# A change to a kernel

A Trainium2 kernel in Tile. Each change is traced through the code before it is run; then its result is given, and at the end why.

## The inputs

From the reference program:

~~~python
D_MODEL = 1024
BATCH = 1
SEQ = 1024
DEPTH = 2
CTX_LEN = 256
GRID_W = 64
EPS = 1e-6
SSD_HEADS = 16
SSD_HEAD_DIM = 64
SSD_WIDTH = SSD_HEADS * SSD_HEAD_DIM
SSD_GROUPS = 2
SSD_STATE = 128
SSD_CONV = 5
SSD_CHUNK = 128
SSD_XBC = SSD_WIDTH + 2 * SSD_GROUPS * SSD_STATE
DT_MIN = 0.001
DT_MAX = 0.1
ATT_HEADS = 8
ATT_KV_HEADS = 2
ATT_HEAD_DIM = 64
ATT_WIDTH = ATT_HEADS * ATT_HEAD_DIM
ATT_KV_WIDTH = ATT_KV_HEADS * ATT_HEAD_DIM
WINDOW = 128
ATT_BLOCK = 128
ROPE_BASE = 10000.0
CONV_WIDTH = 512
CONV_KERNEL = 31
MIX_WIDTH = SSD_WIDTH + ATT_WIDTH + CONV_WIDTH
IN_SIZES = (SSD_XBC, SSD_WIDTH, 2 * SSD_HEADS, ATT_WIDTH, ATT_KV_WIDTH, ATT_KV_WIDTH, ATT_WIDTH, 2 * CONV_WIDTH, CONV_WIDTH)
IN_WIDTH = sum(IN_SIZES)
kernel_name = 'hybrid_ssd_swa_conformer_prefix_block'
_drawn_inputs = setup_inputs
def setup_inputs(seed: int = 0) -> dict:
    key = jax.random.key(seed)
    ks = jax.random.split(key, 24)
    f32 = jnp.float32
    def nrm(k, shape, s):
        return jax.random.normal(k, shape, f32) * s
    u = jax.random.uniform(ks[10], (DEPTH, 2, SSD_HEADS), f32)
    dt0 = jnp.exp(u * (math.log(DT_MAX) - math.log(DT_MIN)) + math.log(DT_MIN))
    return {
        'x': nrm(ks[0], (BATCH, SEQ, D_MODEL), 1.0),
        'c': nrm(ks[1], (BATCH, D_MODEL), 1.0),
        'ctx': nrm(ks[2], (BATCH, CTX_LEN, D_MODEL), 1.0),
        'c_ctx': nrm(ks[3], (D_MODEL,), 1.0),
        'w_mod': nrm(ks[4], (DEPTH, D_MODEL, 3 * D_MODEL), 0.5 * D_MODEL ** -0.5),
        'b_mod': nrm(ks[5], (DEPTH, 3 * D_MODEL), 0.02),
        'norm_w': 1.0 + nrm(ks[6], (DEPTH, D_MODEL), 0.02),
        'w_in': nrm(ks[7], (DEPTH, D_MODEL, IN_WIDTH), D_MODEL ** -0.5),
        'ssd_conv_w': nrm(ks[8], (DEPTH, SSD_CONV, SSD_XBC), SSD_CONV ** -0.5),
        'ssd_conv_b': nrm(ks[9], (DEPTH, SSD_XBC), 0.02),
        'ssd_dt_bias': dt0 + jnp.log(-jnp.expm1(-dt0)),
        'ssd_a_log': jnp.log(jax.random.uniform(ks[11], (DEPTH, 2, SSD_HEADS), f32, 1.0, 16.0)),
        'ssd_d': 1.0 + nrm(ks[12], (DEPTH, SSD_HEADS), 0.1),
        'ssd_norm_w': 1.0 + nrm(ks[13], (DEPTH, SSD_WIDTH), 0.02),
        'attn_sink': nrm(ks[14], (DEPTH, ATT_HEADS), 0.5),
        'conv_dw_w': nrm(ks[15], (DEPTH, CONV_KERNEL, CONV_WIDTH), CONV_KERNEL ** -0.5),
        'conv_dw_b': nrm(ks[16], (DEPTH, CONV_WIDTH), 0.02),
        'conv_ln_w': 1.0 + nrm(ks[17], (DEPTH, CONV_WIDTH), 0.02),
        'conv_ln_b': nrm(ks[18], (DEPTH, CONV_WIDTH), 0.02),
        'conv_pw_w': nrm(ks[19], (DEPTH, CONV_WIDTH, CONV_WIDTH), CONV_WIDTH ** -0.5),
        'conv_pw_b': nrm(ks[20], (DEPTH, CONV_WIDTH), 0.02),
        'w_out': nrm(ks[21], (DEPTH, MIX_WIDTH, D_MODEL), MIX_WIDTH ** -0.5),
        'final_norm_w': 1.0 + nrm(ks[22], (D_MODEL,), 0.02),
    }
def setup_inputs(seed=0):
    import zlib
    import numpy as np
    out = dict(_drawn_inputs(seed))
    spreads = {}
    factors = {'ctx': 4.62,
     'norm_w': 6.397,
     'ssd_conv_b': 6.573,
     'ssd_d': 5.122,
     'ssd_norm_w': 8.0,
     'attn_sink': 8.0,
     'conv_dw_b': 8.0,
     'conv_ln_w': 8.0,
     'conv_ln_b': 8.0,
     'conv_pw_b': 8.0,
     'final_norm_w': 2.815}
    for name, (base, spread) in spreads.items():
        noise = np.random.default_rng([zlib.crc32(name.encode()), seed]).standard_normal(out[name].shape)
        drawn = base * np.exp(spread * noise) if base else spread * noise
        out[name] = jnp.asarray(drawn.astype(out[name].dtype))
    for name, factor in factors.items():
        out[name] = (out[name] * factor).astype(out[name].dtype)
    return out
~~~

## The kernel

This version passes the check below. Parts that the changes do not touch are left out, as marked.

~~~python
from contextlib import ExitStack
import numpy as np
import concourse.bass as bass
import concourse.tile as tile
from concourse import mybir
from concourse.masks import make_identity
F32 = mybir.dt.float32
F32R = mybir.dt.float32r
BF16 = mybir.dt.bfloat16
I32 = mybir.dt.int32
AF = mybir.ActivationFunctionType
ALU = mybir.AluOpType
PSUM = bass.MemoryType.PSUM
DRAM = bass.MemoryType.DRAM
P = 128
DEPTH = 2
SEQ = 1024
CTX = 256
T = SEQ + CTX
NCH = T // P
D = 1024
KD = D // P
EPS = 1e-6
NEG = -3.0e38
C_X, C_B, C_C, C_Z, C_DT = 0, 1024, 1280, 1536, 2560
C_Q, C_K, C_V, C_AG = 2592, 3104, 3232, 3360
C_VAL, C_GT, C_CG = 3872, 4384, 4896
CTXB = (0, 256)
LATB = ((256, 512), (768, 512))
ALLB = (CTXB,) + LATB
R_BMOD, R_NW, R_CW, R_CB, R_SNW, R_DWB, R_LNW, R_LNB, R_PWB = 0, 24, 32, 92, 104, 112, 116, 120, 124
TCARGS = dict(schedule_with_timeline_sim=True)
RA = 1340
NW = 4
NR = 4
# ... lines 36 to 38 left out
def build(tc, A, out, stop=None, dbg=None):
# ... lines 40 to 42 left out
    def pool(name, bufs=1, space=None, stack=es, side=None):
# ... lines 44 to 52 left out
    hp = pool("hp", 8)
    wp = pool("wp", NW)
    dp = pool("dram", 1, DRAM)
    pj = pool("pj", 2, PSUM)
    def f32(ap):
        return ap.bitcast(F32)
    def f32r(ap):
        return ap.bitcast(F32R)
    def mm(o, l, r, start=True, stop=True):
        nc.tensor.matmul(o, l, r, start=start, stop=stop)
    def flat(ap):
        return ap.rearrange("p a b -> p (a b)")
    ident = cp.tile([P, P], F32, name="ident")
# ... lines 66 to 86 left out
    vec1, vec2, alog, dtb, dvec, sinkv, nsink = [], [], [], [], [], [], []
# ... lines 88 to 90 left out
    ystat = cp.tile([P, 2, NCH], F32, name="ystat")
    xTd = [dp.tile([P, KD, T], F32, name=f"xT{l}") for l in range(DEPTH)]
    oTd = [dp.tile([P, 16, T], F32, name=f"oT{l}") for l in range(DEPTH)]
# ... lines 94 to 105 left out
        for q, ps in zip(qs, ps_list):
# ... lines 107 to 119 left out
    def h_tiles(l):
        if l not in hcur:
            hcur[l] = ([hp.tile([P, T], F32R, tag="hA", name=f"hh{d}") for d in range(KD)],
                       [hp.tile([P, T], F32R, tag="hB", name=f"hl{d}") for d in range(KD)])
        return hcur[l]
    def norm_h(l, off, n, xs, r, np_, tag, **kw):
        hi, lo = h_tiles(l)
        ci = 1 if off < CTX else 0
        for d in range(KD):
            h = hi[d][:, off:off + n]
            t = np_.tile([P, 512], F32, tag=tag, name="hn", **kw)[:, 0:n]
            nc.vector.scalar_tensor_tensor(out=t, in0=xs[d], scalar=gmod[l][:, d, ci:ci + 1], in1=r, op0=ALU.mult, op1=ALU.mult)
            nc.scalar.activation(out=h, in_=t, func=AF.Identity, bias=shift(l, d, ci))
            nc.vector.scalar_tensor_tensor(out=lo[d][:, off:off + n], in0=t, scalar=shift(l, d, ci), in1=f32(h), op0=ALU.add, op1=ALU.subtract)
    def rsqrt(t, ms, count):
        y, x, a, b = (t[:, i, :] for i in range(4))
        nc.vector.tensor_scalar(out=x, in0=ms, scalar1=1.0 / count, scalar2=EPS, op0=ALU.mult, op1=ALU.add)
        nc.vector.tensor_scalar(out=y.bitcast(I32), in0=x.bitcast(I32), scalar1=-0.5, scalar2=1597463007.0, op0=ALU.mult, op1=ALU.add)
        for _ in range(4):
            nc.vector.scalar_tensor_tensor(out=a, in0=y, scalar=-0.5, in1=y, op0=ALU.mult, op1=ALU.mult)
            nc.vector.tensor_tensor(out=b, in0=a, in1=x, op=ALU.mult)
            nc.vector.scalar_tensor_tensor(out=y, in0=b, scalar=1.5, in1=y, op0=ALU.add, op1=ALU.mult)
        return y
    class SumSq:
        def __init__(self, np_, n, bufs=3):
            self.np_, self.n, self.acc, self.new, self.bufs = np_, n, None, None, bufs
        def add(self, ap):
            sq = self.np_.tile([P, 512], F32, tag="sq", name="sq", bufs=self.bufs)
            s = sq[:, 0:self.n]
            nc.scalar.activation(out=s, in_=ap, func=AF.Square)
            if self.acc is None:
                self.acc = s
                return
            if self.new is not None:
                nc.gpsimd.tensor_tensor(out=self.acc, in0=self.acc, in1=self.new, op=ALU.add)
            self.new = s
        def rsqrt(self, ps, count):
            nb = self.n // P
            nc.gpsimd.tensor_tensor(out=self.acc, in0=self.acc, in1=self.new, op=ALU.add)
            for i in range(nb):
# ... lines 160 to 167 stand in the diff
    with ExitStack() as st:
        ip = pool("init", 1, None, st)
# ... lines 170 to 173 left out
        nc.sync.dma_start(out=r3[0:8], in_=A["c"].rearrange("b (r p) -> (b r) p", p=P))
        nc.sync.dma_start(out=r3[8:16], in_=A["c_ctx"].rearrange("(r p) -> r p", p=P))
# ... lines 176 to 182 left out
        for part in (1, 0):
# ... lines 184 to 188 left out
        pt = tr()
# ... lines 190 to 197 left out
        def vectors(l):
# ... lines 199 to 213 left out
            pt = tr()
            nc.tensor.transpose(pt[:, 0:128], r1, ident)
            nc.tensor.transpose(pt[:, 128:252], r2, ident[0:124, 0:124])
            v1 = cp.tile([P, P], F32, name=f"vec1_{l}")
# ... lines 218 to 238 left out
        xraw = [hp.tile([P, T], F32, tag="hB", name=f"xr{d}") for d in range(KD)]
        hi, lo = h_tiles(0)
# ... lines 241 to 243 left out
        for off, n in ALLB:
# ... lines 245 to 249 left out
            rb = pj.tile([P, 512], F32, tag="pj", name="rb")
# ... lines 251 to 254 left out
            for d in range(KD):
                pt = tr()
                for i in range(n // P):
                    nc.tensor.transpose(pt[:, i * P:(i + 1) * P], xtok[off // P + i][:, d * P:(d + 1) * P], ident)
                per = D // n
# ... lines 260 to 266 left out
        for part in (1, 0):
# ... lines 268 to 276 left out
        for off, n in ALLB:
            ci = 1 if off < CTX else 0
            for d in range(KD):
                h, x = hi[d][:, off:off + n], xch[off, d]
                g = gmod[0][:, d, ci:ci + 1]
                nc.scalar.activation(out=h, in_=x, func=AF.Identity, scale=g, bias=shift(0, d, ci))
                if d % 2 or d == 6:
                    eng = nc.gpsimd if d % 2 else nc.vector
                    nc.vector.tensor_scalar(out=x, in0=x, scalar1=g, scalar2=shift(0, d, ci), op0=ALU.mult, op1=ALU.add)
                    eng.tensor_tensor(out=lo[d][:, off:off + n], in0=x, in1=f32(h), op=ALU.subtract)
                else:
# ... lines 288 to 293 stand in the diff
            hi = wp.tile([P, 4, P], F32R, tag="wh", name="wh")
# ... lines 295 to 301 stand in the diff
        units = []
        for u in range(2):
            def dmas(raw, u=u):
                o = 0
                for c0, w in cols:
                    nc.sync.dma_start(out=raw[:, :, o:o + w], in_=v[:, u * 4:u * 4 + 4, c0:c0 + w])
                    o += w
            units.append(split_unit(dmas, m))
        return units
    def load_wo(l, d):
        w = A["w_out"][l]
        c = slice(d * P, (d + 1) * P)
        v = w.rearrange("(k p) c -> p k c", p=P)
        units = []
        for u in range(4):
            def dmas(raw, u=u):
                if u == 2:
                    for g in range(2):
                        r0 = 1024 + g * 256
                        nc.sync.dma_start(out=raw[g * 64:(g + 1) * 64, :, :], in_=w[r0:r0 + 256, c].rearrange("(r p) c -> p r c", p=64))
                else:
                    nc.sync.dma_start(out=raw, in_=v[:, u * 4:u * 4 + 4, c])
            units.append(split_unit(dmas))
        return units
    def gemm1(units, rh, rl, n, m=P, order=None):
        ps = pj.tile([P, 512], F32, tag="pj", name="pj")
        o = ps[0:m, 0:n]
        ks = order or list(range(len(units) * 4))
        for k in ks:
            wh, wl = units[k // 4]
            h, w_ = rh(k), wh[:, k % 4, 0:m]
            mm(o, w_, h, start=(k == ks[0]), stop=False)
            mm(o, w_, rl(k), start=False, stop=False)
            mm(o, wl[:, k % 4, 0:m], h, start=False, stop=(k == ks[-1]))
        return o
    def gemm(l, units, blocks, use, m=P):
# ... lines 338 to 343 stand in the diff
        def tick(self):
            if not self.todo and self.prev is None:
                return
            ps = pj.tile([P, 512], F32, tag="pj", name="pm")
            if self.prev is not None:
                l, m, mr = self.prev
                self.prev = None
                mm(ps[:, 256:258], mr, sel2)
                nc.scalar.activation(out=modT[l][:, m, :], in_=ps[:, 256:258], func=AF.Identity, bias=vec1[l][:, R_BMOD + m:R_BMOD + m + 1])
                if m == 15:
                    scale_vec(l)
            if self.todo:
                l, m = self.todo.pop(0)
                us = []
                for u in range(2):
                    with tc.high_priority(WAHEAD):
                        t = wp.tile([P, 4, P], F32, tag="wr", name="wm", bufs=NR)
                        nc.sync.dma_start(out=t, in_=A["w_mod"][l].rearrange("(k p) c -> p k c", p=P)[:, u * 4:u * 4 + 4, m * P:(m + 1) * P])
                    us.append(t)
                for k in range(KD):
                    j = k % 4
                    mm(ps[32 * j:32 * j + 32, 0:P], sc32[:, k, :], us[k // 4][:, k % 4, :], start=(k < 4), stop=(k >= 4))
                mr = self.mp.tile([P, P], F32, tag="mr", name="mr", bufs=2)
                nc.scalar.activation(out=mr, in_=ps[:, 0:P], func=AF.Copy)
                self.prev = (l, m, mr)
    def ssd_section(l, last):
        v1 = vec1[l]
        gblocks = LATB if last else ALLB
        with ExitStack() as st:
            sp = pool(f"sd{l}", 1, None, st)
            pp = pool(f"sdp{l}", 1, PSUM, st)
# ... lines 375 to 387 stand in the diff
                nc.tensor.transpose(pdt[:, c * 32:(c + 1) * 32], dtr[0:32, c * P:(c + 1) * P], ident[0:32, 0:32])
            def d1(name, keep=False, dt_=F32):
# ... lines 390 to 441 left out
            for g in range(2):
# ... lines 443 to 445 left out
                for c0, t in ((0, cs), (48, ld)):
# ... lines 447 to 451 left out
                    nc.vector.tensor_tensor(out=q[2], in0=x, in1=q[1], op=ALU.subtract)
                nc.gpsimd.memset(qq[:, :, 96:P], -1.0)
                lt = sp.tile([P, T], BF16, tag=f"L{g}", name="L")
                for b0 in range(0, NCH, 4):
                    nb = min(4, NCH - b0)
                    pr = pp.tile([P, 1024], BF16, tag="sm", name="pr", bufs=3)
                    for c in range(b0, b0 + nb):
                        nc.tensor.transpose(pr[:, (c - b0) * P:(c - b0 + 1) * P], qq[:, c, :], identb)
                    nc.scalar.activation(out=lt[:, b0 * P:(b0 + nb) * P], in_=pr[:, 0:nb * P], func=AF.Copy)
# ... lines 461 to 488 stand in the diff
                gl = ra("gl")
                nc.gpsimd.memset(gl[:, 0:15], 0.0)
                nc.gpsimd.memset(gl[:, 271:301], 0.0)
                nc.gpsimd.memset(gl[:, 1325:1340], 0.0)
                hi, lo = hcur[l]
                for off, n in gblocks:
                    h, lw = (lambda k: hi[k][:, off:off + n]), (lambda k: lo[k][:, off:off + n])
                    sg = sp.tile([P, 512], F32, tag="sz", name="sg", bufs=3)
                    nc.scalar.activation(out=sg[:, 0:n], in_=gemm1(wg, h, lw, n), func=AF.Tanh, scale=0.5)
# ... lines 498 to 500 left out
                def taps():
                    for off, n in gblocks:
                        u0 = off if off < CTX else off + 30
                        u = sp.tile([P, 512], F32, tag="u", name="u", bufs=2)[:, 0:n]
                        nc.scalar.activation(out=u, in_=gl[:, u0:u0 + n], func=AF.Identity, scale=vec2[l][:, 0, j:j + 1], bias=v1[:, R_DWB + j:R_DWB + j + 1])
                        for t in range(1, 31):
                            g_, w_ = gl[:, u0 + t:u0 + t + n], vec2[l][:, t, j:j + 1]
                            nc.vector.scalar_tensor_tensor(out=u, in0=g_, scalar=w_, in1=u, op0=ALU.mult, op1=ALU.add)
                        nc.sync.dma_start(out=uTd[l][:, j, off:off + n], in_=u)
# ... lines 510 to 516 stand in the diff
                    ps = sm()
                    for c in range(b0, b0 + nb):
                        nc.tensor.transpose(ps[:, (c - b0) * P:(c - b0 + 1) * P], bt[:, c * P:(c + 1) * P], ident)
                    nc.scalar.activation(out=flat(btok[:, b0:b0 + nb, :]), in_=ps[:, 0:nb * P], func=AF.Copy)
                ct = conv5(C_C + g * P, 10 + g, sp.tile([P, T], F32, tag="ct", name="ct"))
# ... lines 522 to 529 left out
            def inputs(i):
                xk = [sp.tile([P, 2, 256], F32, tag="xk", name="xk", bufs=7) for _ in range(5)]
                for jj in range(2):
                    acc = conv5(C_X + (2 * i + jj) * P, 2 * i + jj)
# ... lines 534 to 541 left out
            def half(i, xk):
# ... lines 543 to 600 left out
                for si, (cf, cb) in enumerate(steps):
# ... lines 602 to 607 left out
                    if si < 9:
                        stp = sm()
                        for d, c in ((0, cf), (1, cb)):
                            xs = sp.tile([P, 256], F32, tag="xs", name="xs", bufs=2)
# ... lines 612 to 636 left out
            while mod.todo or mod.prev:
                mod.tick()
    def att_section(l, last):
        SW = [i ^ 16 for i in range(32)]
# ... lines 641 to 646 stand in the diff
            KH = [sa.tile([P, T], F32R, name=f"kh{g}") for g in range(2)]
            KL = [sa.tile([P, T], F32R, name=f"kl{g}") for g in range(2)]
            qt = sa.tile([P, 4, T], F32, name="qt")
            vtok = sa.tile([P, NCH, P], F32, name="vtok")
            with ExitStack() as st2:
# ... lines 652 to 654 left out
                nc.sync.dma_start(out=cos, in_=A["rope_cos"])
# ... lines 656 to 666 left out
                def use_k(off, n, ps):
                    kb = sb.tile([P, 512], F32, tag="kb", name="kb")
                    rope(kb[:, 0:n], off, n, ps)
                    cols = slice(off, off + n)
                    for g in range(2):
                        a, b = slice(g * 64, g * 64 + 64), slice(64 - g * 64, 128 - g * 64)
                        nc.scalar.activation(out=KH[g][a, cols], in_=kb[a, 0:n], func=AF.Copy)
                        nc.scalar.activation(out=KH[g][b, cols], in_=kb[a, 0:n], func=AF.Copy)
                        nc.vector.tensor_tensor(out=KL[g][a, cols], in0=kb[a, 0:n], in1=f32(KH[g][a, cols]), op=ALU.subtract)
                        nc.vector.tensor_tensor(out=KL[g][b, cols], in0=kb[a, 0:n], in1=f32(KH[g][a, cols]), op=ALU.subtract)
                gemm(l, load_w(l, ((C_K, P),)), ALLB, use_k)
# ... lines 678 to 684 stand in the diff
                gemm(l, load_w(l, ((C_V, P),)), ALLB, use_v)
                for r in range(4):
# ... lines 687 to 704 stand in the diff
                for g in range(2):
                    a, b = slice(g * 64, g * 64 + 64), slice(64 - g * 64, 128 - g * 64)
                    t = sp.tile([P, 4, P], F32R, tag="Q", name="Q", bufs=3)
                    nc.scalar.activation(out=t[a], in_=qt[a, :, nb_], func=AF.Copy)
                    nc.vector.tensor_tensor(out=t[b], in0=qt[a, :, nb_], in1=f32(t[a]), op=ALU.subtract)
                    Q.append(t)
# ... lines 711 to 713 left out
                sm_ = sums[:, 2, :]
                op = pp.tile([P, 512], F32, tag="o", name="o")
# ... lines 716 to 723 stand in the diff
                        for i in mpos:
                            mm(ss[:, i, :], identb, mask_lt if kb[i] < n else mask_gt, start=False, stop=True)
                        j = g * 4 + r
                        s = flat(ss[:, 0:nk, :])
                        nc.vector.tensor_reduce(out=ns[:, j:j + 1], in_=s, axis=mybir.AxisListType.X, op=ALU.max)
                        nc.vector.tensor_scalar(out=nm[:, j:j + 1], in0=ns[:, j:j + 1], scalar1=-0.125, scalar2=nsink[l][:, j:j + 1], op0=ALU.mult, op1=ALU.min)
                        p = sp.tile([P, 5, P], F32, tag="p", name="p", bufs=6)
# ... lines 731 to 737 stand in the diff
                        if i % 2:
                            nc.vector.tensor_copy(out=ptt, in_=pt)
                        else:
                            nc.scalar.activation(out=ptt, in_=pt, func=AF.Copy)
                        mm(op[g * 64:(g + 1) * 64, :], vtok[:, b, g * 64:(g + 1) * 64], ptt, start=(i == 0), stop=(i == nk - 1))
                nc.vector.tensor_tensor(out=ns, in0=sinkv[l], in1=nm, op=ALU.add)
# ... lines 744 to 750 stand in the diff
                        mm(rb[g * 64:(g + 1) * 64, r * P:(r + 1) * P], sm_[:, j:j + 1].to_broadcast([P, 64]), ident)
                rs = sp.tile([P, 512], F32, tag="ptt", name="rs", bufs=2)
                nc.scalar.activation(out=rs, in_=rb, func=AF.Copy)
                nc.vector.tensor_tensor(out=qt[:, :, nb_], in0=op.rearrange("p (a b) -> p a b", b=P), in1=rs.rearrange("p (a b) -> p a b", b=P), op=ALU.mult)
            def att_gate(off, n):
                for r in range(4):
                    w = load_w(l, ((C_AG + r * 64, 64), (C_AG + 256 + r * 64, 64)))
                    def use_g(off, n, ps, r=r):
                        sz = sp.tile([P, 512], F32, tag="sg", name="sz", bufs=SG)
                        nc.scalar.activation(out=sz[:, 0:n], in_=ps, func=AF.Tanh, scale=0.5)
                        nc.vector.scalar_tensor_tensor(out=sz[:, 0:n], in0=sz[:, 0:n], scalar=1.0, in1=ps, op0=ALU.add, op1=ALU.mult)
                        nc.gpsimd.tensor_tensor(out=sz[:, 0:n], in0=qt[:, r, off:off + n], in1=sz[:, 0:n], op=ALU.mult)
                        nc.sync.dma_start(out=oTd[l][:, 8 + r, off:off + n], in_=sz[:, 0:n])
                    gemm(l, w, ((off, n),), use_g)
            def z_gate(J):
                w = load_w(l, ((C_Z + J * P, P),))
                acc = sacc[0]
                if J % 4 == 0:
                    acc = sacc[0] = sp.tile([P, T], F32, tag="acc", name="acc")
                def use_z(off, n, ps):
                    sz = sp.tile([P, 512], F32, tag="sg", name="sz", bufs=SG)[:, 0:n]
                    y = sp.tile([P, 512], F32, tag="sg", name="y", bufs=SG)[:, 0:n]
                    nc.sync.dma_start(out=y, in_=yTd[l][:, J, off:off + n])
                    nc.scalar.activation(out=sz, in_=ps, func=AF.Tanh, scale=0.5)
                    nc.vector.scalar_tensor_tensor(out=sz, in0=sz, scalar=1.0, in1=ps, op0=ALU.add, op1=ALU.mult)
                    nc.gpsimd.tensor_tensor(out=y, in0=y, in1=sz, op=ALU.mult)
                    nc.sync.dma_start(out=oTd[l][:, J, off:off + n], in_=y)
                    ac = acc[:, off:off + n]
                    if J % 4 == 0:
                        nc.scalar.activation(out=ac, in_=y, func=AF.Square)
                    else:
                        nc.scalar.activation(out=sz, in_=y, func=AF.Square)
                        nc.gpsimd.tensor_tensor(out=ac, in0=ac, in1=sz, op=ALU.add)
# ... lines 784 to 796 stand in the diff
                nc.gpsimd.tensor_tensor(out=sm1, in0=us[:, 0, :], in1=us[:, 1, :], op=ALU.add)
                nc.gpsimd.tensor_tensor(out=sm1, in0=sm1, in1=us[:, 2, :], op=ALU.add)
                nc.gpsimd.tensor_tensor(out=sm1, in0=sm1, in1=us[:, 3, :], op=ALU.add)
                pm = pj.tile([P, 512], F32, tag="pj", name="pm")[:, 0:n]
                mm(pm, ones, sm1)
                for k in range(4):
                    nc.vector.scalar_tensor_tensor(out=us[:, k, :], in0=pm, scalar=-1.0 / 512, in1=us[:, k, :], op0=ALU.mult, op1=ALU.add)
# ... lines 804 to 887 stand in the diff
                xs = []
# ... lines 889 to 895 stand in the diff
                    ss.add(xb)
                    xs.append(xb)
                ps = pp.tile([P, 512], F32, tag="ms", name="ms")
# ... lines 899 to 908 stand in the diff
                            nc.tensor.transpose(pt[:, d * P:(d + 1) * P], xs[q * 4 + d][:, i * P:(i + 1) * P], ident)
                        c = slice(q * 512, q * 512 + 512)
                        if q:
                            nc.vector.scalar_tensor_tensor(out=ot[:, c], in0=pt, scalar=r[:, i:i + 1], in1=fnw[:, c], op0=ALU.mult, op1=ALU.mult)
                        else:
                            nc.scalar.activation(out=ot[:, c], in_=pt, func=AF.Copy, scale=r[:, i:i + 1])
# ... lines 915 to 943 stand in the diff
            for d in range(KD):
                nc.sync.dma_start(out=dbg["h"][d], in_=f32(hcur[l][0][d]))
        if stop == (l, "h"):
            break
# ... lines 948 to 957 stand in the diff
        lo_, hi_, c0 = dbg["orange"]
        nc.sync.dma_start(out=dbg["o"][:, lo_:hi_, c0:T], in_=oTd[dbg.get("layer", 0)][:, lo_:hi_, c0:T])
    es.close()
def rope_tables():
# ... lines 962 to 964 left out
    row, col = t // 64, t % 64
# ... lines 966 to 979 left out
def kernel(**inputs):
# ... lines 981 to 983 left out
    arrays, A = {}, {}
# ... lines 985 to 987 left out
    for n, a in feeds.items():
        arrays[n] = a
        A[n] = nc.dram_tensor(n, a.shape, mybir.dt.from_np(a.dtype), kind="ExternalInput").ap()
# ... lines 991 to 995 left out
~~~

## The check

Each version is built for the chip and then run in the instruction-level simulator with its race detector on. The run must end, and the outputs must be finite and agree with the reference within bounds. A version can fail by a data race, a semaphore race, a deadlock, NaN or inf, wrong values, a read of memory that it has not written, or a refusal by the build. The simulator fills memory that was never written with NaN and refuses most reads of bytes that still belong to an earlier tile. Tile gives a tile its slot at its first write; tiles of one tag take their slots in the order in which the code first writes them, while other ready work may be reordered; a deadlock over slots is found when the kernel is built.

## Change 1, to the kernel above

~~~diff
--- before.py
+++ after.py
@@ -160,8 +160,8 @@
                 mm(ps[:, i:i + 1], self.acc[:, i * P:(i + 1) * P], ones[:, 0:1])
             t = self.np_.tile([P, 4, 4], F32, tag="nt", name="nt", bufs=2)
             return rsqrt(t[:, :, 0:nb], ps[:, 0:nb], count)
-        def rows(self, ps, count):
-            r = self.rsqrt(ps, count)
+        def rows(self, ps, count, cols=None):
+            r = self.rsqrt(ps if cols is None else cols, count)
             for i in range(self.n // P):
                 mm(ps[:, i * P:(i + 1) * P], r[:, i:i + 1].to_broadcast([P, P]), ident)
             return ps[:, 0:self.n]
@@ -288,6 +288,7 @@
                     nc.vector.scalar_tensor_tensor(out=x, in0=x, scalar=g, in1=f32(h), op0=ALU.mult, op1=ALU.subtract)
                     nc.scalar.activation(out=lo[d][:, off:off + n], in_=x, func=AF.Identity, bias=shift(0, d, ci))
         vectors(1)
+    low_eng = [nc.gpsimd]
     def split_unit(dmas, m=P, w=4):
         with tc.high_priority(WAHEAD):
             raw = wp.tile([P, 4, P], F32, tag="wr", name="wr", bufs=NR)
@@ -295,7 +296,7 @@
             lo = wp.tile([P, 4, P], F32R, tag="wl", name="wl")
             dmas(raw)
             nc.scalar.activation(out=hi[:, :, 0:m], in_=raw[:, :, 0:m], func=AF.Copy)
-            nc.gpsimd.tensor_tensor(out=lo[:, :, 0:m], in0=raw[:, :, 0:m], in1=f32(hi[:, :, 0:m]), op=ALU.subtract)
+            low_eng[0].tensor_tensor(out=lo[:, :, 0:m], in0=raw[:, :, 0:m], in1=f32(hi[:, :, 0:m]), op=ALU.subtract)
         return hi, lo
     def load_w(l, cols, m=P):
         v = A["w_in"][l].rearrange("(k p) c -> p k c", p=P)
@@ -338,6 +339,30 @@
         hi, lo = hcur[l]
         for off, n in blocks:
             use(off, n, gemm1(units, lambda k: hi[k][:, off:off + n], lambda k: lo[k][:, off:off + n], n, m))
+    def stage(l, off, n, ops, ks, raw_tile, row_tile):
+        v1 = vec1[l]
+        rows = {}
+        for k in ks:
+            if k < 8 and k // 4 not in rows:
+                ps = row_tile()
+                for i in range(n // P):
+                    c = off // P + i
+                    mm(ps[:, i * P:(i + 1) * P], ystat[:, k // 4, c:c + 1].to_broadcast([P, P]), ident)
+                rows[k // 4] = ps[:, 0:n]
+            raw = raw_tile()[:, 0:n]
+            nc.gpsimd.dma_start(out=raw, in_=oTd[l][:, k, off:off + n])
+            f = 1.0 if k < 8 else 0.5
+            if k < 8:
+                nc.vector.scalar_tensor_tensor(out=raw, in0=raw, scalar=v1[:, R_SNW + k:R_SNW + k + 1], in1=rows[k // 4], op0=ALU.mult, op1=ALU.mult)
+            hi, lo = ops[k]
+            nc.scalar.activation(out=hi, in_=raw, func=AF.Copy, scale=f)
+            nc.vector.scalar_tensor_tensor(out=lo, in0=raw, scalar=f, in1=f32(hi), op0=ALU.mult, op1=ALU.subtract)
+    def hp_ops():
+        res = []
+        for k in range(16):
+            t = hp.tile([P, T], F32R, tag="hA" if k < 8 else "hB", name="hx")
+            res.append((t[:, 0:512], t[:, 512:1024]))
+        return res
     class Modulation:
         def __init__(self, todo, mp):
             self.todo, self.mp, self.prev = list(todo), mp, None
@@ -375,13 +400,42 @@
             def sm():
                 return pp.tile([P, 512], F32, tag="sm", name="sm", bufs=3)
             mod = Modulation([(0, m) for m in range(16, 24)] + [(1, m) for m in range(24)] if l == 0 else [], sp)
+            w = load_w(l, ((C_DT, 32),), m=32)
+            def use_dt(off, n, ps):
+                nc.scalar.activation(out=dtr[0:32, off:off + n], in_=ps, func=AF.Copy)
             def ra(name):
                 return sp.tile([P, RA], F32, tag="ra", name=name, bufs=NRA)
-            w = load_w(l, ((C_DT, 32),), m=32)
+            def conv5_parts(col, j, dst=None):
+                raw = ra("raw")
+                nc.gpsimd.memset(raw[:, 0:2], 0.0)
+                nc.gpsimd.memset(raw[:, 258:262], 0.0)
+                nc.gpsimd.memset(raw[:, 1286:1288], 0.0)
+                w = load_w(l, ((col, P),))
+                dst = raw if dst is None else dst
+                def use(off, n, ps):
+                    o = off + 2 if off < CTX else off + 6
+                    nc.scalar.activation(out=raw[:, o:o + n], in_=ps, func=AF.Copy)
+                    i0, o0, n = {0: (0, 0, 256), 256: (260, 256, 510), 768: (770, 766, 514)}[off]
+                    acc = sp.tile([P, 516], F32, tag="ac", name="acc", bufs=2)[:, 0:n]
+                    nc.scalar.activation(out=acc, in_=raw[:, i0:i0 + n], func=AF.Identity, scale=v1[:, R_CW + j:R_CW + j + 1], bias=v1[:, R_CB + j:R_CB + j + 1])
+                    for t in range(1, 5):
+                        cw = R_CW + 12 * t + j
+                        nc.vector.scalar_tensor_tensor(out=acc, in0=raw[:, i0 + t:i0 + t + n], scalar=v1[:, cw:cw + 1], in1=acc, op0=ALU.mult, op1=ALU.add)
+                    d = dst[:, o0:o0 + n]
+                    nc.scalar.activation(out=d, in_=acc, func=AF.Tanh)
+                    nc.vector.scalar_tensor_tensor(out=d, in0=d, scalar=1.0, in1=acc, op0=ALU.add, op1=ALU.mult)
+                return dst, lambda blocks: gemm(l, w, blocks, use)
+            def conv5(col, j, dst=None):
+                dst, part = conv5_parts(col, j, dst)
+                part(ALLB)
+                mod.tick()
+                return dst
             dtr = ra("dtr")
-            def use_dt(off, n, ps):
-                nc.scalar.activation(out=dtr[0:32, off:off + n], in_=ps, func=AF.Copy)
-            gemm(l, w, ALLB, use_dt, m=32)
+            gemm(l, w, ALLB[0:2], use_dt, m=32)
+            bt0, bt0_part = conv5_parts(C_B, 8)
+            bt0_part(ALLB[0:2])
+            gemm(l, w, ALLB[2:], use_dt, m=32)
+            bt0_part(ALLB[2:])
             mod.tick()
             pdt = sm()
             for c in range(NCH):
@@ -461,28 +515,6 @@
                 nc.scalar.dma_start(out=csd[l][g].rearrange("a d f h t -> (a d f h) t"), in_=lt[0:48, :])
                 L.append(lt)
             ecs3, ws3, cd3 = v3(ecs), v3(ws), v3(cd)
-            def conv5(col, j, dst=None):
-                raw = ra("raw")
-                nc.gpsimd.memset(raw[:, 0:2], 0.0)
-                nc.gpsimd.memset(raw[:, 258:262], 0.0)
-                nc.gpsimd.memset(raw[:, 1286:1288], 0.0)
-                w = load_w(l, ((col, P),))
-                dst = raw if dst is None else dst
-                def use(off, n, ps):
-                    o = off + 2 if off < CTX else off + 6
-                    nc.scalar.activation(out=raw[:, o:o + n], in_=ps, func=AF.Copy)
-                    i0, o0, n = {0: (0, 0, 256), 256: (260, 256, 510), 768: (770, 766, 514)}[off]
-                    acc = sp.tile([P, 516], F32, tag="ac", name="acc", bufs=2)[:, 0:n]
-                    nc.scalar.activation(out=acc, in_=raw[:, i0:i0 + n], func=AF.Identity, scale=v1[:, R_CW + j:R_CW + j + 1], bias=v1[:, R_CB + j:R_CB + j + 1])
-                    for t in range(1, 5):
-                        cw = R_CW + 12 * t + j
-                        nc.vector.scalar_tensor_tensor(out=acc, in0=raw[:, i0 + t:i0 + t + n], scalar=v1[:, cw:cw + 1], in1=acc, op0=ALU.mult, op1=ALU.add)
-                    d = dst[:, o0:o0 + n]
-                    nc.scalar.activation(out=d, in_=acc, func=AF.Tanh)
-                    nc.vector.scalar_tensor_tensor(out=d, in0=d, scalar=1.0, in1=acc, op0=ALU.add, op1=ALU.mult)
-                gemm(l, w, ALLB, use)
-                mod.tick()
-                return dst
             def conv_gemm(j):
                 wg = load_w(l, ((C_GT + j * P, P),))
                 wv = load_w(l, ((C_VAL + j * P, P),))
@@ -510,7 +542,7 @@
                 return taps
             groups = {}
             def bc_group(g):
-                bt = conv5(C_B + g * P, 8 + g)
+                bt = conv5(C_B + g * P, 8 + g) if g else bt0
                 btok = sp.tile([P, NCH, P], F32, tag="btok", name="btok")
                 for b0 in range(0, NCH, 4):
                     nb = min(4, NCH - b0)
@@ -641,6 +673,7 @@
         SG = 3
         v1 = vec1[l]
         qblocks = LATB if last else ALLB
+        first = []
         with ExitStack() as st:
             sa = pool(f"ata{l}", 1, None, st)
             pp = pool(f"atp{l}", 1, PSUM, st)
@@ -678,7 +711,7 @@
                 def use_v(off, n, ps):
                     vt = sb.tile([P, 512], F32, tag="kb", name="vt")
                     nc.scalar.activation(out=vt[:, 0:n], in_=ps, func=AF.Copy)
-                    pt = pp.tile([P, 512], F32, tag="pt", name="pt")
+                    pt = pp.tile([P, 512], F32, tag="pt", name="pt", bufs=2)
                     for i in range(n // P):
                         nc.tensor.transpose(pt[:, i * P:(i + 1) * P], vt[:, i * P:(i + 1) * P], ident)
                     nc.vector.tensor_copy(out=flat(vtok[:, off // P:(off + n) // P, :]), in_=pt[:, 0:n])
@@ -687,18 +720,26 @@
                     w = load_w(l, ((C_Q + r * 64, 64), (C_Q + 256 + r * 64, 64)))
                     gemm(l, w, qblocks, lambda off, n, ps, r=r: rope(qt[:, r, off:off + n], off, n, ps))
             sp = pool(f"atc{l}", 1, None, st)
+            strips = flat(pp.tile([P, 3, 512], F32, name="strips"))
+            cols = [strips[:, 1280 + 16 * i:1296 + 16 * i] for i in range(3)]
+            nstrip = [0]
+            def strip():
+                i = nstrip[0] % 2
+                nstrip[0] += 1
+                return i, strips[:, 640 * i:640 * i + 640].rearrange("p (a b) -> p a b", b=P)
             def core(n):
                 if n < 2:
                     kb = [0, 1]
                 else:
                     kb = [0, 1] + ([n - 1] if n > 2 else []) + [n] + ([n + 1] if n < NCH - 1 else [])
                 mpos = [i for i, b in enumerate(kb) if b >= 2 and b != n]
-                runs = []
-                for i, b in enumerate(kb):
-                    if runs and runs[-1][0] + runs[-1][2] == b and runs[-1][2] < 4 and i // 4 == runs[-1][1] // 4:
-                        runs[-1][2] += 1
-                    else:
-                        runs.append([b, i, 1])
+                runs = [[], []]
+                for si, rn in enumerate(runs):
+                    for i, b in enumerate(kb):
+                        if rn and rn[-1][0] + rn[-1][2] == b and (5 * si + i) % 4:
+                            rn[-1][2] += 1
+                        else:
+                            rn.append([b, i, 1])
                 nk = len(kb)
                 nb_ = slice(n * P, (n + 1) * P)
                 Q = []
@@ -716,8 +757,8 @@
                 for g in range(2):
                     pr = []
                     for r in range(4):
-                        ss = pp.tile([P, 5, P], F32, tag="s", name="s", bufs=2)
-                        for b, i, cnt in runs:
+                        si, ss = strip()
+                        for b, i, cnt in runs[si]:
                             for ki, K in enumerate((KH[g], KL[g])):
                                 fin = ki == 1 and not any(x in range(i, i + cnt) for x in mpos)
                                 mm(flat(ss[:, i:i + cnt, :]), Q[g][:, r, :], K[:, b * P:(b + cnt) * P], start=(ki == 0), stop=fin)
@@ -731,7 +772,7 @@
                         nc.scalar.activation(out=flat(p[:, 0:nk, :]), in_=s, func=AF.Exp, scale=0.125, bias=nm[:, j:j + 1], accum_out=sm_[:, j:j + 1])
                         pr.append(p)
                     for i, b in enumerate(kb):
-                        pt = pp.tile([P, 512], F32, tag="pt", name="pt")
+                        pt = pp.tile([P, 512], F32, tag="pt", name="pt", bufs=2)
                         for r in range(4):
                             nc.tensor.transpose(pt[:, r * P:(r + 1) * P], pr[r][:, i, :], ident)
                         ptt = sp.tile([P, 512], F32, tag="ptt", name="ptt", bufs=2)
@@ -744,7 +785,7 @@
                 nc.scalar.activation(out=ns, in_=ns, func=AF.Exp)
                 nc.vector.tensor_tensor(out=sm_, in0=sm_, in1=ns, op=ALU.add)
                 nc.vector.reciprocal(out=sm_, in_=sm_)
-                rb = pp.tile([P, 512], F32, tag="pt", name="rb")
+                rb = pp.tile([P, 512], F32, tag="pt", name="rb", bufs=2)
                 for r in range(4):
                     for g in range(2):
                         j = g * 4 + r
@@ -784,13 +825,13 @@
                 gemm(l, w, qblocks, use_z)
                 if J % 4 == 3:
                     c0 = qblocks[0][0] // P
-                    ps = pj.tile([P, 512], F32, tag="pj", name="pz")
+                    ps = cols[2]
                     for c in range(c0, NCH):
                         mm(ps[:, c:c + 1], acc[:, c * P:(c + 1) * P], ones[:, 0:1])
                     t = sp.tile([P, 4, NCH], F32, tag="nt", name="yn", bufs=2)
                     nc.vector.tensor_copy(out=ystat[:, J // 4, c0:], in_=rsqrt(t[:, :, c0:], ps[:, c0:NCH], 512))
             sacc = [None]
-            def conv_tail(off, n):
+            def conv_norm(bi, off, n):
                 us = sp.tile([P, 4, 512], F32, tag="us", name="us")[:, :, 0:n]
                 nc.sync.dma_start(out=us, in_=uTd[l][:, :, off:off + n])
                 sm1 = sp.tile([P, 512], F32, tag="sq", name="sq", bufs=3)[:, 0:n]
@@ -804,84 +845,87 @@
                 ss = SumSq(sp, n)
                 for k in range(4):
                     ss.add(us[:, k, :])
-                r = ss.rows(pj.tile([P, 512], F32, tag="pj", name="pv"), 512)
+                r = ss.rsqrt(cols[bi % 2], 512)
+                pv = pj.tile([P, 512], F32, tag="pj", name="pv")[:, 0:n]
+                for i in range(n // P):
+                    mm(pv[:, i * P:(i + 1) * P], r[:, i:i + 1].to_broadcast([P, P]), ident)
+                for k in range(4):
+                    nc.vector.tensor_tensor(out=us[:, k, :], in0=us[:, k, :], in1=pv, op=ALU.mult)
                 for k in range(4):
                     th = sp.tile([P, 512], F32, tag="sq", name="th", bufs=3)[:, 0:n]
-                    nc.vector.tensor_tensor(out=us[:, k, :], in0=us[:, k, :], in1=r, op=ALU.mult)
                     nc.scalar.activation(out=us[:, k, :], in_=us[:, k, :], func=AF.Identity, scale=v1[:, R_LNW + k:R_LNW + k + 1], bias=v1[:, R_LNB + k:R_LNB + k + 1])
                     nc.scalar.activation(out=th, in_=us[:, k, :], func=AF.Tanh)
                     nc.vector.scalar_tensor_tensor(out=us[:, k, :], in0=th, scalar=1.0, in1=us[:, k, :], op0=ALU.add, op1=ALU.mult)
+                return us
+            def conv_gate(m, off, n, sg):
                 hi, lo = hcur[l]
+                w = load_w(l, ((C_CG + m * P, P),))
+                ps = gemm1(w, lambda k: hi[k][:, off:off + n], lambda k: lo[k][:, off:off + n], n)
+                nc.scalar.activation(out=sg, in_=ps, func=AF.Tanh, scale=0.5)
+                nc.vector.scalar_tensor_tensor(out=sg, in0=sg, scalar=1.0, in1=ps, op0=ALU.add, op1=ALU.mult)
+            def conv_out(m, off, n, us, sg):
+                pw = wp.tile([P, 4, P], F32, tag="wr", name="pw", bufs=NR)
+                nc.sync.dma_start(out=pw, in_=A["conv_pw_w"][l].rearrange("(k p) c -> p k c", p=P)[:, :, m * P:(m + 1) * P])
+                po = pj.tile([P, 512], F32, tag="pj", name="po")[:, 0:n]
+                for k in range(4):
+                    mm(po, pw[:, k, :], us[:, k, :], start=(k == 0), stop=(k == 3))
+                nc.vector.scalar_tensor_tensor(out=sg, in0=po, scalar=v1[:, R_PWB + m:R_PWB + m + 1], in1=sg, op0=ALU.add, op1=ALU.mult)
+                nc.sync.dma_start(out=oTd[l][:, 12 + m, off:off + n], in_=sg)
+            def conv_tail(off, n, us):
                 for m in range(4):
-                    w = load_w(l, ((C_CG + m * P, P),))
-                    ps = gemm1(w, lambda k: hi[k][:, off:off + n], lambda k: lo[k][:, off:off + n], n)
                     sg = sp.tile([P, 512], F32, tag="sg", name="sg", bufs=SG)[:, 0:n]
-                    nc.scalar.activation(out=sg, in_=ps, func=AF.Tanh, scale=0.5)
-                    nc.vector.scalar_tensor_tensor(out=sg, in0=sg, scalar=1.0, in1=ps, op0=ALU.add, op1=ALU.mult)
-                    pw = wp.tile([P, 4, P], F32, tag="wr", name="pw", bufs=NR)
-                    nc.sync.dma_start(out=pw, in_=A["conv_pw_w"][l].rearrange("(k p) c -> p k c", p=P)[:, :, m * P:(m + 1) * P])
-                    po = pj.tile([P, 512], F32, tag="pj", name="po")[:, 0:n]
-                    for k in range(4):
-                        mm(po, pw[:, k, :], us[:, k, :], start=(k == 0), stop=(k == 3))
-                    nc.vector.scalar_tensor_tensor(out=sg, in0=po, scalar=v1[:, R_PWB + m:R_PWB + m + 1], in1=sg, op0=ALU.add, op1=ALU.mult)
-                    nc.sync.dma_start(out=oTd[l][:, 12 + m, off:off + n], in_=sg)
+                    conv_gate(m, off, n, sg)
+                    conv_out(m, off, n, us, sg)
+            def rest():
+                zs = list(range(8))
+                per = 8 // len(qblocks)
+                for bi, (off, n) in enumerate(qblocks[:-1]):
+                    us = conv_norm(bi, off, n)
+                    for _ in range(per):
+                        z_gate(zs.pop(0))
+                        yield
+                    conv_tail(off, n, us)
                     yield
-            def filler():
-                for J in range(8):
+                off, n = qblocks[-1]
+                us = conv_norm(len(qblocks) - 1, off, n)
+                for J in zs:
                     z_gate(J)
                     yield
-                for off, n in qblocks:
-                    yield from conv_tail(off, n)
-            fl = filler()
-            blocks = list(qblocks)
+                for blk in qblocks:
+                    att_gate(*blk)
+                    yield
+                acc = sp.tile([P, T], F32, tag="acc", name="acc")
+                sgs = [acc[:, 0:n], acc[:, n:2 * n]] + [sp.tile([P, 512], F32, tag="sq", name="sgl", bufs=3) for _ in range(2)]
+                for m in range(4):
+                    conv_gate(m, off, n, sgs[m])
+                ops = hp_ops()
+                stage(l, 256, 512, ops, range(16), lambda: flat(sp.tile([P, 5, P], F32, tag="p", name="raw", bufs=6)),
+                      lambda: pp.tile([P, 512], F32, tag="pt", name="rg", bufs=2))
+                for m in range(4):
+                    conv_out(m, off, n, us, sgs[m])
+                first.extend(ops)
+            fl = rest()
             for n in range(2 if last else 0, NCH):
                 with tc.high_priority(AHEAD):
                     core(n)
                 next(fl, None)
-                next(fl, None)
-                if (n + 1) * P == sum(blocks[0]):
-                    att_gate(*blocks.pop(0))
             for _ in fl:
                 pass
-    def out_section(l, last):
-        blocks = LATB if last else ALLB
-        v1 = vec1[l]
+        return first
+    def out_section(l, last, o0):
         RX = 9
+        low_eng[0] = nc.vector
         with ExitStack() as st:
             sp = pool(f"ou{l}", 1, None, st)
             pp = pool(f"oup{l}", 2, PSUM, st)
-            def slots(off, n, where):
-                res = []
-                if n < 512:
-                    for _ in range(8):
-                        t = sp.tile([P, 2, 512], F32R, tag="ho", name="ho", bufs=16)
-                        res += [t[:, 0, :].rearrange("p (a b) -> p a b", a=2), t[:, 1, :].rearrange("p (a b) -> p a b", a=2)]
-                elif where == "ho":
-                    for _ in range(16):
-                        res.append(sp.tile([P, 2, 512], F32R, tag="ho", name="ho", bufs=16))
-                else:
-                    for k in range(16):
-                        t = hp.tile([P, T], F32R, tag="hA" if k < 8 else "hB", name="hx")
-                        res.append(t[:, 0:1024].rearrange("p (a b) -> p a b", a=2))
-                return res
             def ring(name):
                 return sp.tile([P, 512], F32, tag="rx", name=name, bufs=RX)
-            def stage(off, n, ops, ks):
-                rows = []
-                for g in range(2):
-                    ps = pp.tile([P, 512], F32, tag="ms", name="rg")
-                    for i in range(n // P):
-                        c = off // P + i
-                        mm(ps[:, i * P:(i + 1) * P], ystat[:, g, c:c + 1].to_broadcast([P, P]), ident)
-                    rows.append(ps[:, 0:n])
-                for k in ks:
-                    raw = sp.tile([P, 512], F32, tag="raw", name="raw", bufs=4)[:, 0:n]
-                    nc.gpsimd.dma_start(out=raw, in_=oTd[l][:, k, off:off + n])
-                    f = 1.0 if k < 8 else 0.5
-                    if k < 8:
-                        nc.vector.scalar_tensor_tensor(out=raw, in0=raw, scalar=v1[:, R_SNW + k:R_SNW + k + 1], in1=rows[k // 4], op0=ALU.mult, op1=ALU.mult)
-                    nc.scalar.activation(out=ops[k][:, 0, :], in_=raw, func=AF.Copy, scale=f)
-                    nc.vector.scalar_tensor_tensor(out=ops[k][:, 1, :], in0=raw, scalar=f, in1=f32(ops[k][:, 0, :]), op0=ALU.mult, op1=ALU.subtract)
+            def raw_tile():
+                return sp.tile([P, 512], F32, tag="raw", name="raw", bufs=4)
+            def row_tile():
+                return pp.tile([P, 512], F32, tag="ms", name="rg")
+            def ho(name="ho"):
+                return sp.tile([P, 2, 512], F32R, tag="ho", name=name, bufs=16)
             def products(off, n, ops, ks):
                 ci = 1 if off < CTX else 0
                 ss = SumSq(sp, n)
@@ -889,7 +933,7 @@
                 for d in range(KD):
                     xb = ring("xb")[:, 0:n]
                     nc.sync.dma_start(out=xb, in_=xTd[l][:, d, off:off + n])
-                    ps = gemm1(load_wo(l, d), lambda k: ops[k][:, 0, :], lambda k: ops[k][:, 1, :], n, order=ks)
+                    ps = gemm1(load_wo(l, d), lambda k: ops[k][0], lambda k: ops[k][1], n, order=ks)
                     nc.vector.scalar_tensor_tensor(out=xb, in0=ps, scalar=gate(l, d, ci), in1=xb, op0=ALU.mult, op1=ALU.add)
                     if not last:
                         nc.sync.dma_start(out=xTd[l + 1][:, d, off:off + n], in_=xb)
@@ -899,10 +943,10 @@
                 return xs, ss.rsqrt(ps, D) if last else ss.rows(ps, D)
             def finish(off, n, xs, r):
                 if not last:
-                    norm_h(l + 1, off, n, xs, r, sp, "rx", bufs=RX)
+                    norm_h(l + 1, off, n, xs, r, sp, "raw", bufs=4)
                     return
                 for i in range(n // P):
-                    ot = flat(f32(sp.tile([P, 2, 512], F32R, tag="ho", name="ot", bufs=16)))
+                    ot = flat(f32(ho("ot")))
                     for q in range(2):
                         pt = pp.tile([P, 512], F32, tag="pt", name="pt", bufs=4)
                         for d in range(4):
@@ -915,29 +959,36 @@
                             nc.gpsimd.tensor_tensor(out=ot[:, c], in0=ot[:, c], in1=fnw[:, c], op=ALU.mult)
                     t0 = off - CTX + i * P
                     nc.sync.dma_start(out=out[0, t0:t0 + P, :], in_=ot)
-            ks = list(range(8)) + list(range(12, 16)) + list(range(8, 12))
+            ks = list(range(16))
             if last:
-                o0, o1 = slots(256, 512, "ho"), slots(768, 512, "hp")
-                stage(256, 512, o0, ks)
-                stage(768, 512, o1, ks)
+                o1 = [ho() for _ in ks]
+                o1 = [(t[:, 0, :], t[:, 1, :]) for t in o1]
+                stage(l, 768, 512, o1, ks, raw_tile, row_tile)
                 r0 = products(256, 512, o0, ks)
-                fnw = flat(f32(sp.tile([P, 2, 512], F32R, tag="ho", name="fnw", bufs=16)))
+                fnw = flat(f32(ho("fnw")))
                 nc.scalar.dma_start(out=fnw, in_=A["final_norm_w"].partition_broadcast(P))
                 finish(256, 512, *r0)
                 r1 = products(768, 512, o1, ks)
                 finish(768, 512, *r1)
             else:
-                o0, oc = slots(256, 512, "hp"), slots(0, 256, "ho")
-                stage(256, 512, o0, ks)
-                stage(0, 256, oc, ks)
+                oc = []
+                for _ in range(8):
+                    t = ho()
+                    oc += [(t[:, i, 0:256], t[:, i, 256:512]) for i in range(2)]
+                stage(l, 0, 256, oc, ks, raw_tile, row_tile)
+                o1 = [ho() for _ in range(8)]
+                o1 = [(t[:, 0, :], t[:, 1, :]) for t in o1]
+                stage(l, 768, 512, o1, ks[:8], raw_tile, row_tile)
                 r0 = products(256, 512, o0, ks)
-                o1 = slots(768, 512, "ho")
-                stage(768, 512, o1, ks)
+                hi, lo = h_tiles(l + 1)
+                o1 += [(hi[d][:, 768:T], lo[d][:, 768:T]) for d in range(KD)]
                 finish(256, 512, *r0)
                 rc = products(0, 256, oc, ks)
+                stage(l, 768, 512, o1, ks[8:], raw_tile, row_tile)
                 finish(0, 256, *rc)
                 r1 = products(768, 512, o1, ks)
                 finish(768, 512, *r1)
+        low_eng[0] = nc.gpsimd
     for l in range(DEPTH):
         last = l == DEPTH - 1
         if "h" in dbg and l == dbg.get("layer", 0):
@@ -948,10 +999,10 @@
         ssd_section(l, last)
         if stop == (l, "ssd"):
             break
-        att_section(l, last)
+        first = att_section(l, last)
         if stop == (l, "att"):
             break
-        out_section(l, last)
+        out_section(l, last, first)
         if stop == (l, "out"):
             break
     if "o" in dbg:
~~~

### Trace

1. The hunks, in order.
- `rows` gains `cols`. No printed caller passes it.
- `low_eng` selects the engine for the low half in `split_unit`: GpSimd by default, Vector inside `out_section`.
- `stage` and `hp_ops` become shared helpers. `hx` tiles use tags `hA` and `hB`.
- `conv5_parts` is hoisted. The B convolution of group 0 interleaves with the dt projection (tags `ra`, `wh`, `wl`, `wr`, `ac`).
- `bc_group(0)` takes `bt0`.
- Attention: tag `pt` goes to 2 buffers. One 3-bank tile `strips` replaces tag `s`, `runs` is per strip, and `cols` holds statistics columns.
- The convolution tail is split into `conv_norm`, `conv_gate`, `conv_out`. `rest()` replaces `filler`, ending by staging block 256 into `hp`.
- `out_section` receives `o0`, and tag `ho` carries different operands. `norm_h` uses tag `raw`. `ks` is 0..15.
- The section calls pass `first` on.

2. `rows(ps, count, cols=None)` with `cols` absent computes `self.rsqrt(ps, count)` as before. Closed.

3. `low_eng[0].tensor_tensor(out=lo, in0=raw, in1=f32(hi))` has SBUF operands starting at partition 0. Both engines may do this. The list is reset by `low_eng[0] = nc.gpsimd` after the section. Closed.

4. The dt interleave. Does it exhaust the weight slots? `load_w` for dt takes 2 units and `conv5_parts(C_B, 8)` takes 2 more. That is 4 live `wh` and 4 live `wl` against `NW = 4`, and the delayed `gemm(l, w, ALLB[2:], use_dt, m=32)` reads the first two. No fifth unit is written before that read. `bt0_part(ALLB[0:2])` writes raw columns 2..257 and 262..773. Block 256 reads from 260 for 510 outputs and 4 taps, so up to 260+4+509 = 773. Block 768 then reads 770 onward with `o0 = 766`. The in-place write of block 256 ended at column 765, so 770 and up remain raw. Closed. The value of `NRA` is in left-out lines.

5. PSUM in attention: `pj` 2, `strips` 3 (6144 bytes), `pt` 2, `o` 1, which is 8 banks. Previously it was 2 + 4 + 1 + 1 = 8. It fits.

6. Strip geometry. Strip 0 is columns 0..639: blocks 0..3 in bank 0, block 4 in bank 1. Strip 1 is 640..1279: blocks 0..2 in bank 1, blocks 3..4 in bank 2. The cut `(5 * si + i) % 4` is zero at i=4 for si=0 and i=3 for si=1, exactly the bank edges.
   For n=5, kb=[0,1,4,5,6]. Strip 0 gets [0,0,2], [4,2,2], [6,4,1]. Strip 1 gets [0,0,2], [4,2,1], [5,3,2]. No matmul crosses a bank.
   For n=3, strip 1 gets [0,0,3], [3,3,2]. For n=9, kb=[0,1,8,9], strip 1 gets [0,0,2], [8,2,1], [9,3,1].

7. Does a later `start` clear bits that a mask matmul needs? The Trainium skill's PSUM page says a first matmul clears the bits of the whole bank in its quadrants. At n=5 strip 0, the mask on i=2 adds after run [4,2,2], the last start in bank 0. The mask on i=4 adds after run [6,4,1], the last start in bank 1. Strip 1 masks i=2 after [4,2,1] in bank 1 and i=4 after [5,3,2] in bank 2. All bits are set.
   Across strips, bank 1 is shared, as is bank 2 with `cols`. They belong to one tensor, so accesses by two engines in a bank are serialized and TensorE pairs keep queue order. The `ones` products into `cols` are single-shot groups traced between cores or after the last one. Closed.

8. `cols[i]` is 16 wide: `z_gate` writes c up to 9, `conv_norm` writes i up to 3, and each read covers only the written columns. The last ends at 1328, inside 1536. Closed.

9. `rest()` yields. Layer 0: per = 8//3 = 2, giving (2+1)+(2+1)+4 = 10 yields for 10 cores. Layer 1: 4+1+4 = 9 for 8 cores. Thus `att_gate` comes only after all cores, and `qt` is complete. `stage(l, 256, ...)` follows all `z_gate`, both or all `att_gate`, and `conv_tail` of block 256, so oTd columns 256..767 are written for k 0..15. `ystat` is filled at J=3 and J=7. Closed.

10. `hp_ops` slots. The 16 `hx` tiles reuse the slots of `hcur[l]`. Its last readers are the four `conv_gate` calls for the final block, placed before `stage`. `conv_out` reads `us`, `pw` and `sgs`, and nothing of `hcur[l]`. No wait points backward. `sgs` uses `acc` 0..1023 of 1280 and two of three `sq` slots. Closed.

11. `out_section`, layer 0. `oc` takes 8 `ho` tiles, `o1` takes 8 more, so 16 of 16. The upper half of `o1` lives in columns 768..1279 of layer 1's h tiles. Their first write is in `finish(256)`, after `products(256)` has read `o0`. `finish(768)` overwrites those columns after `products(768)`. `finish` here takes `raw`, not `ho`. No further `ho` tile is needed. Closed.

12. `out_section`, layer 1. `o1 = [ho() for _ in ks]` with `ks = list(range(16))` gives 16 tiles of tag `ho`, and `bufs=16`. `stage(l, 768, 512, o1, ks, ...)` first writes all 16. Then `products(256, 512, o0, ks)` reads `o0`, which lies in `hp`, and frees no `ho` slot. Next comes `fnw = flat(f32(ho("fnw")))`, the 17th tile, first written by `nc.scalar.dma_start(out=fnw, ...)`. Which release supplies it?
   Every `o1` tile is read by `products(768, 512, o1, ks)` for each d=0..7, traced later. So `fnw`, and after it `ot`, wait for d=7 of that second call.

13. Can `products(768)` reach d=7 without `finish(256)`? It needs `xb = ring("xb")`, tag `rx`, `RX = 9`. `products(256)` holds 8 tiles in `xs` until `finish` has transposed them. For 768, d=0 takes the ninth slot. d=1 is the tenth tile and needs a release of one of the held ones.
   `xs[0]` is read by transposes for i=0..3. Tag `pt` has 4 buffers: (i0,q0), (i0,q1), (i1,q0), (i1,q1). The fifth, (i2,q0), needs the first freed. Its reader is `nc.scalar.activation(out=ot[:, c], in_=pt, ...)`, and `ot` is itself a `ho` tile behind `fnw`. So i=2 never transposes, and `xs[0]` is never released.

14. Might the matmuls run ahead of `xb`? `gemm1` writes `pj`, 2 buffers. d=0 finishes through its `xb`, d=1 and d=2 may fill both banks, and d=3 needs d=1's read, which needs `xb` of d=1. The matmuls of d=7, last readers of `o1`, cannot issue. The cycle is closed: `fnw`/`ot` wait on `o1`, `o1` on `products(768)`, that on `rx`, `rx` on `finish(256)`, and that on `ot`.
   The old last branch put `o0` in `ho` and `o1` in `hp`, so `products(256)` freed `ho` before `fnw`.

15. Weighing. Step 13's cycle rests on printed counts (16 of 16 `ho`, 9 `rx`, 4 `pt`, 2 `pj`) and holds for every schedule. No space, race or value fault emerged elsewhere. The forecast is a deadlock over slots in the last layer's output section, expected when the kernel is built.

Verdict before the run: it deadlocks (chance of passing: 4 in 100).

### Result

The version deadlocked.

~~~text
DeadlockException: Deadlock detected!
Tile xb_21810 (needed by I-21811, InstDMACopy from kernel.py::935) is waiting for a slot of tag 'rx' of pool 'ou1' (bufs=9); all of that tag's slots are held by xb_21010, xb_21089, xb_21168, xb_21248, xb_21328, xb_21408, xb_21488, xb_21568, xb_21731.
Tile fnw_21669 (needed by I-21670, InstDMACopy from kernel.py::969) is waiting for a slot of tag 'ho' of pool 'ou1' (bufs=16); all of that tag's slots are held by ho_20912, ho_20913, ho_20914, ho_20915, ho_20916, ho_20917, ho_20918, ho_20919, ho_20920, ho_20921, ho_20922, ho_20923, ho_20924, ho_20925, ho_20926, ho_20927.
Tile pt_21702 (needed by I-21703, InstMatmult from kernel.py::953) is waiting for a slot of tag 'pt' (without tag= or offset=, a tile's tag is its name) of pool 'oup1' (bufs=4); all of that tag's slots are held by pt_21672, pt_21679, pt_21687, pt_21694.
Tile pj_21996 (needed by I-21997, InstMatmult from kernel.py::62) is waiting for a slot of tag 'pj' (without tag= or offset=, a tile's tag is its name) of pool 'pj' (bufs=2); all of that tag's slots are held by pj_21837, pj_21916.
Tile wh_22052 (needed by I-22055, InstActivation from kernel.py::298) is waiting for a slot of tag 'wh' (without tag= or offset=, a tile's tag is its name) of pool 'wp' (bufs=4); all of that tag's slots are held by wh_21972, wh_21978, wh_21984, wh_21991.
Tile wr_22131 (needed by I-22134, InstDMACopy from kernel.py::324) is waiting for a slot of tag 'wr' (without tag= or offset=, a tile's tag is its name) of pool 'wp' (bufs=4); all of that tag's slots are held by wr_22051, wr_22057, wr_22063, wr_22070.
If the tiles on a line above must be live at the same time, raise bufs= for their tag or give some of them another tag.
  line 1043, in kernel: with tile.TileContext(nc, **TCARGS) as tc:
~~~

## Trying a fix

Steps 12 to 14 found this fault. The message matches: `fnw_21669` waits on tag 'ho' (bufs=16), all sixteen held by `ho_20912` to `ho_20927`, the `o1` tiles; 'rx', 'pt' and 'pj' are full behind it. `fnw` and `ot` need slots free after `products(256, ...)`; tag `hA`, which `o0` leaves then, supplies them without more space.

~~~diff
--- before.py
+++ after.py
@@ -947,5 +947,5 @@
                     return
                 for i in range(n // P):
-                    ot = flat(f32(ho("ot")))
+                    ot = f32(hp.tile([P, T], F32R, tag="hA", name="ot")[:, 0:D])
                     for q in range(2):
                         pt = pp.tile([P, 512], F32, tag="pt", name="pt", bufs=4)
@@ -966,5 +966,5 @@
                 stage(l, 768, 512, o1, ks, raw_tile, row_tile)
                 r0 = products(256, 512, o0, ks)
-                fnw = flat(f32(ho("fnw")))
+                fnw = f32(hp.tile([P, T], F32R, tag="hA", name="fnw")[:, 0:D])
                 nc.scalar.dma_start(out=fnw, in_=A["final_norm_w"].partition_broadcast(P))
                 finish(256, 512, *r0)
~~~

The eight `hA` slots hold `o0` for k 0 to 7, last read in `products(256, ...)`, which needs only eight of nine `rx` slots. Then `fnw` keeps one and seven serve the eight `ot` tiles, each freed by its output DMA. `finish(256, ...)` can release `xs`, so `products(768, ...)` proceeds. No slot is added. The remaining risk is a race or a numerical fault elsewhere that the deadlock hid, since the simulator never ran; that weighs less than the closed cycle. Chance of passing: 85 in 100.

The patched version passed the check.

The run confirms that the slot cycle is gone and that the rest of the change passes the check; the patched version was not run on a chip. The patch cures the fault for the check. It keeps the whole change except that `fnw` and `ot` leave tag `ho`: with `fnw` held, seven `hA` slots serve the `ot` tiles, so the eighth waits for an earlier output DMA. Taking `fnw` from `hB`, whose slots `o0` also leaves after `products(256, ...)`, would leave all eight `hA` slots to `ot`.

## Why change 1 failed

By the stated check, a tile gets its slot at its first write, in code order within a tag, so a tile of a full tag must wait for a release. That release must not itself need the waiting tile. Before the change, `slots(256, 512, "ho")` held `o0`, so the first `products` freed the `ho` slots before `fnw` asked for one.

On a chip. The build stops while the instructions are being ordered, so no program exists and nothing reaches a chip.

The trace in hindsight. The forecast was right, and steps 12 to 14 decided it. Step 4 left `NRA` open, as it stands in left-out lines. Step 14 also predicted the `pj` stall at d=3, which the two held `pj` tiles fit. The patched version leaves the dt interleave, the strips, the shared columns and the early staging as they were, so its pass agrees with the closings of steps 4 to 11 for this check, though no run tested one of those hunks alone. The trace named no second fault.

To carry over. When staged operands are moved between pools, recount each tag with the later tiles that borrow it. Check that the release such a borrower waits for does not itself need the borrower's output, here through the `rx` tiles held for `finish`.
